# A change to a kernel

A Trainium2 kernel in raw Bass. Each change is traced through the code before it is run; then its result is given, and at the end why.

## The inputs

From the reference program:

~~~python
D_MODEL = 1024
BATCH = 1
SEQ = 2048
DEPTH = 1
HEAD_DIM = 64
ATTN_WIDTH = D_MODEL // 2
N_HEADS = ATTN_WIDTH // HEAD_DIM
N_KV_HEADS = 2
KV_GROUP = N_HEADS // N_KV_HEADS
KV_WIDTH = N_KV_HEADS * HEAD_DIM
WINDOW = 128
ATTN_BLOCK = 128
ROPE_THETA = 10000.0
NEG_INF = -1e30
LRU_WIDTH = D_MODEL - ATTN_WIDTH
LRU_BLOCKS = 8
LRU_BLOCK_DIM = LRU_WIDTH // LRU_BLOCKS
CONV_WIDTH = 4
LRU_C = 8.0
MIX_WIDTH = ATTN_WIDTH + LRU_WIDTH
IN_WIDTH = ATTN_WIDTH + 2 * KV_WIDTH + 2 * LRU_WIDTH
N_EXPERTS = 64
TOP_K = 8
N_GROUPS = 8
TOPK_GROUPS = 4
D_EXPERT = D_MODEL // 4
ROUTED_SCALE = 2.5
MOE_BLOCK = 128
ALPHA = (2.0 * DEPTH) ** 0.25
BETA = (8.0 * DEPTH) ** -0.25
NORM_EPS = 1e-5
kernel_name = "hymba_swa_rglru_moe_deepnorm"
_drawn_inputs = setup_inputs
def setup_inputs(seed: int = 0) -> dict:
    key = jax.random.key(seed)
    ks = jax.random.split(key, 32)
    L = DEPTH
    f32 = jnp.float32
    def nrm(k, shape, scale):
        return jax.random.normal(k, shape, f32) * scale
    u = jax.random.uniform(ks[8], (L, LRU_WIDTH), f32, minval=0.9, maxval=0.999)
    s = u ** (1.0 / LRU_C)
    lam = jnp.log(s) - jnp.log1p(-s)
    return {
        "x": nrm(ks[0], (BATCH, SEQ, D_MODEL), 1.0),
        "w_in": nrm(ks[1], (L, D_MODEL, IN_WIDTH), D_MODEL ** -0.5),
        "conv_w": nrm(ks[2], (L, CONV_WIDTH, LRU_WIDTH), CONV_WIDTH ** -0.5),
        "conv_b": nrm(ks[3], (L, LRU_WIDTH), 0.02),
        "w_rg": nrm(ks[4], (L, LRU_BLOCKS, LRU_BLOCK_DIM, LRU_BLOCK_DIM), LRU_BLOCK_DIM ** -0.5),
        "b_rg": nrm(ks[5], (L, LRU_WIDTH), 0.02),
        "w_ig": nrm(ks[6], (L, LRU_BLOCKS, LRU_BLOCK_DIM, LRU_BLOCK_DIM), LRU_BLOCK_DIM ** -0.5),
        "b_ig": nrm(ks[7], (L, LRU_WIDTH), 0.02),
        "lam": lam,
        "sinks": nrm(ks[9], (L, N_HEADS), 0.5),
        "g_attn": 1.0 + nrm(ks[10], (L, ATTN_WIDTH), 0.02),
        "g_lru": 1.0 + nrm(ks[11], (L, LRU_WIDTH), 0.02),
        "w_out": nrm(ks[12], (L, MIX_WIDTH, D_MODEL), MIX_WIDTH ** -0.5 * BETA),
        "ln1_g": 1.0 + nrm(ks[13], (L, D_MODEL), 0.02),
        "ln1_b": nrm(ks[14], (L, D_MODEL), 0.02),
        "w_router": nrm(ks[15], (L, D_MODEL, N_EXPERTS), D_MODEL ** -0.5),
        "e_bias": nrm(ks[16], (L, N_EXPERTS), 0.01),
        "w_gate": nrm(ks[17], (L, N_EXPERTS, D_MODEL, D_EXPERT), D_MODEL ** -0.5),
        "w_up": nrm(ks[18], (L, N_EXPERTS, D_MODEL, D_EXPERT), D_MODEL ** -0.5),
        "w_down": nrm(ks[19], (L, N_EXPERTS, D_EXPERT, D_MODEL), D_EXPERT ** -0.5 * BETA),
        "ws_gate": nrm(ks[20], (L, D_MODEL, D_EXPERT), D_MODEL ** -0.5),
        "ws_up": nrm(ks[21], (L, D_MODEL, D_EXPERT), D_MODEL ** -0.5),
        "ws_down": nrm(ks[22], (L, D_EXPERT, D_MODEL), D_EXPERT ** -0.5 * BETA),
        "ln2_g": 1.0 + nrm(ks[23], (L, D_MODEL), 0.02),
        "ln2_b": nrm(ks[24], (L, D_MODEL), 0.02),
    }
def setup_inputs(seed=0):
    import zlib
    import numpy as np
    out = dict(_drawn_inputs(seed))
    spreads = {}
    factors = {'b_rg': 4.924, 'b_ig': 4.215, 'sinks': 4.88, 'ln2_g': 2.912, 'ln2_b': 2.849}
    for name, (base, spread) in spreads.items():
        noise = np.random.default_rng([zlib.crc32(name.encode()), seed]).standard_normal(out[name].shape)
        drawn = base * np.exp(spread * noise) if base else spread * noise
        out[name] = __import__('jax').numpy.asarray(drawn.astype(out[name].dtype))
    for name, factor in factors.items():
        out[name] = (out[name] * factor).astype(out[name].dtype)
    return out
~~~

## The kernel

This version passes the check below. Parts that the changes do not touch are left out, as marked.

~~~python
from contextlib import ExitStack
import numpy as np
import concourse.bass as bass
from concourse import mybir
P = 128
D = 1024
SEQ = 2048
TILES = SEQ // P
KC = D // P
HD = 64
HEADS = 8
KVH = 2
ATT = 512
LRU = 512
LC = LRU // P
TAPS = 4
IN_W = 1792
Q_COL, KV_COL, XR_COL, YG_COL = 0, 512, 768, 1280
GROUP = 4
GT = GROUP * P
GROUPS = TILES // GROUP
EXPERTS = 64
TOP_K = 8
EGROUPS = 8
EG_SIZE = EXPERTS // EGROUPS
TOPK_GROUPS = 4
FE = 256
ROUTED_SCALE = 2.5
BLOCKS = SEQ * TOP_K // P + EXPERTS
ROW_W = D + EXPERTS
ROWS = SEQ + P
# ... lines 32 to 35 left out
W_SLOTS = 2
AHEAD = 4
EARLY = 8
HT_AHEAD = 6
# ... lines 40 to 42 left out
WORDS = BLOCKS + AHEAD
NEXT_BIT, RANK_BIT, FIRST_BIT = 6, 12, 19
F = mybir.dt.float32
FR = mybir.dt.float32r
# ... lines 47 to 78 left out
def mixer(nc, x, w_in, conv_w, conv_b, w_rg, b_rg, w_ig, b_ig, lam, sinks, g_attn, g_lru,
# ... lines 80 to 82 left out
    spent = []
    with ExitStack() as ctx:
        def sb(name, shape, dt=F):
            return ctx.enter_context(nc.sbuf_tensor(name, shape, dt))
        def sem(name):
            spent.append(nc.alloc_semaphore(name=name))
            return spent[-1]
# ... lines 90 to 192 left out
        x_in = [sem(f"x_in{i}") for i in range(GROUP)]
# ... lines 194 to 360 left out
        def _(act):
            with nc.allow_non_contiguous_dma("small constants"):
                act.dma_start(lamc, lam[0].rearrange("(c p) -> p c", p=P)).then_inc(ident_lam_in, 16)
                act.dma_start(rows[0:TAPS * LC, :], conv_w[0].rearrange("k (c p) -> (k c) p", p=P)).then_inc(rows_in, 16)
                for i, v in ((0, conv_b), (1, b_rg), (2, b_ig), (4, g_lru)):
                    at = (TAPS + i) * LC
                    act.dma_start(rows[at:at + LC, :], v[0].rearrange("(c p) -> c p", p=P)).then_inc(rows_in, 16)
                at = (TAPS + 3) * LC
# ... lines 369 to 555 left out
        def _(dve):
            def low_x(t, g):
                u = T["x", t, g]
                dve.wait_ge(xhi_s, GROUP * g + t + 1)
                at = slice(t * P, (t + 1) * P)
# ... lines 561 to 794 left out
        def _(pe):
# ... lines 796 to 917 left out
            def halves(b, g):
# ... lines 919 to 969 left out
    def wait(self, eng, sem, behind=0, per=1, of=None):
# ... lines 971 to 1006 left out
def output_and_route(nc, passed, x, w_out, ln1_g, ln1_b, w_router, e_bias, ident, before_h, mixed, ssa, ssl,
                     htab, hT_d, mask, cum, raw_gu, raw_d, wo_hi, wo_lo, early, prefetch, row_out, hT_out, wt_out, acc, kept_out, spent, ahead, load_consts):
    wohi_s, wolo_s, mixed_in = early[1:]
    s_hi, s_lo, psG, psA, shared_in, hi_s, lo_s, first_in, gu_s = ahead
    HALF = KC // 2
    used_up = []
    routes = [(t, 2) for t in range(0, TILES, 2)]
    with ExitStack() as ctx:
        def sb(name, shape, dt=F):
            return ctx.enter_context(nc.sbuf_tensor(name, shape, dt))
        def ps(name, shape):
            return ctx.enter_context(nc.psum_tensor(name, shape, F))
        def sem(name):
            used_up.append(nc.alloc_semaphore(name=name))
            return used_up[-1]
        wo = wo_view(raw_gu)
        wr = sb("wrouter", [P, KC, EXPERTS])
        before = sb("before", [P, EGROUPS, EGROUPS])
# ... lines 1025 to 1036 left out
        hT = [sb(f"hT{i}", [P, KC, P]) for i in range(2)]
# ... lines 1038 to 1161 left out
        def _(act):
            def high(n):
                act.wait_ge(mixed_in[n % 2], 16 * (n // 2 + 1))
                if n >= 2:
                    act.wait_ge(projL_s, n - 1)
                nc.scalar.activation(mT_hi[n % 2][:], mT[n % 2][:], ACT.Copy).then_inc(mhi_s, 1)
# ... lines 1168 to 1213 left out
        def _(dve):
            done = [0]
            def link(ins):
                done[0] += 1
                ins.then_inc(chain_s, 1)
                dve.wait_ge(chain_s, done[0])
# ... lines 1220 to 1269 left out
            def group_order(r):
                w = routes[r][1]
                gj = bcast(gs[:, 0:w, :], 2, EGROUPS)
                gi = bcast(gs[:, 0:w, :], 3, EGROUPS)
# ... lines 1274 to 1348 left out
        def _(pe):
# ... lines 1350 to 1367 left out
            def first_tile():
                pe.wait_ge(mhi_s, 1)
                for part, (left, right) in enumerate(passes):
                    for k in range(KC):
                        acc, k0 = (psA, 0) if k < HALF else (psL, HALF)
# ... lines 1373 to 1397 left out
            def shared_gate_up(n, parts):
                for part in parts:
                    left, right = ((mT_hi, s_hi), (mT_lo, s_hi), (mT_hi, s_lo))[part]
# ... lines 1401 to 1407 left out
                    for k in range(KC):
                        m = nc.tensor.matmul(psG[n], left[n][:, k, :], right[:, k, :],
                                             start=(part == 0 and k == 0), stop=(part == 2 - n and k == KC - 1))
                if parts[-1] == 2 - n:
                    m.then_inc(gu_s, 1)
# ... lines 1413 to 1419 left out
            shared_gate_up(0, (0, 1))
            turn(TILES - 1)
            shared_gate_up(0, (2,))
            route(TILES - 1)
# ... lines 1424 to 1432 stand in the diff
    with ExitStack() as ctx:
        def sb(name, shape, dt=F):
            return ctx.enter_context(nc.sbuf_tensor(name, shape, dt))
        def ps(name, shape):
            return ctx.enter_context(nc.psum_tensor(name, shape, F))
        def sem(name):
            return ctx.enter_context(nc.semaphore(name))
        BF = mybir.dt.bfloat16
        tri = sb("tri", [P, P], BF)
        ones = sb("ones3", [P, P], BF)
        maskb = sb("maskb", [P, TILES, EXPERTS], BF)
        cumb = sb("cumb", [P, TILES + 1, EXPERTS], BF)
# ... lines 1445 to 1451 stand in the diff
        nbi = sb("nbi", [P, EXPERTS], I32)
        nbj = sb("nbj", [P, EXPERTS], I32)
        nb = sb("nb", [P, EXPERTS])
        one = sb("one", [P, EXPERTS])
# ... lines 1456 to 1462 left out
        rank = sb("rank", [P, EXPERTS])
        bs = sb("bs", [P, EXPERTS])
        last_block = sb("last_block", [P, 2])
        bclamp = sb("bclamp", [P, 2])
# ... lines 1467 to 1481 stand in the diff
        psD = psRank[:, 0:8, :].rearrange("p t e -> p (t e)")
        psC = psO[:, 1, :]
        psH = ps("psH", [P, 512])
        psY = ps("psY", [P, 2, 512])
# ... lines 1486 to 1511 left out
        hotp_s = sem("hotp_s")
        hot_s = sem("hot_s")
        disp_s = sem("disp_s")
        idx_s = sem("idx_s")
# ... lines 1516 to 1521 stand in the diff
            return range(sum(DISPATCHED[:n]), sum(DISPATCHED[:n + 1]))
        @block.sync
        def _(sp):
            def load_hT(n):
                sp.wait_ge(hT_out[n % 2], 16 * (n // 2 + 1))
                if n >= DONE + 2:
                    sp.wait_ge(hTlo_s, n - DONE - 1)
                sp.dma_start(hT[n % 2][:], hT_d[n]).then_inc(hT_in[n % 2], 16)
            def load_h(n):
                sp.wait_ge(row_out[n % 2], 16 * (n // 2 + 1))
                if n >= 2:
                    sp.wait_ge(out_s, n - 1)
                sp.dma_start(h[n % 2][:], htab[n * P:(n + 1) * P, 0:D]).then_inc(h_in[n % 2], 16)
            def store(n):
                sp.wait_ge(out_s, n + 1)
                sp.dma_start(acc[n * P:(n + 1) * P, :], out[n % 2][:]).then_inc(acc_out[n % 2], 16)
# ... lines 1538 to 1542 left out
            sp.dma_start(htab[SEQ:ROWS, 0:D], zeros[:]).then_inc(pads_out, 16)
            sp.dma_start(htab[SEQ:ROWS, D:ROW_W], zeros[:, 0:EXPERTS]).then_inc(pads_out, 16)
            sp.dma_start(acc[SEQ:ROWS, :], zeros[:]).then_inc(pads_out, 16)
            load_hT(4)
            load_hT(5)
            prefetch_first(sp)
            for n in range(EARLY):
# ... lines 1550 to 1554 left out
                if n == EARLY - 3:
                    sp.wait_ge(gu_s, EARLY)
                    prefetch_second(sp)
            for k in range(2):
                sp.wait_ge(kept_out[k], 16 * (TILES - EARLY) // 2)
                sp.wait_ge(wt_out[k], 16 * TILES // 4)
            sp.wait_ge(pads_out, 48)
        @block.gpsimd
        def _(pool):
# ... lines 1564 to 1569 stand in the diff
            for k in range(2):
                pool.wait_ge(wt_out[k], 16 * TILES // 4)
            pool.wait_ge(idx_s, 2)
            for k in range(2):
                nc.gpsimd.tensor_copy(gi[k][:], idx[:, k:k + 1]).then_inc(gi_s, 1)
                pool.wait_ge(gi_s, k + 1)
                nc.gpsimd.indirect_dma_start(out=xg[k][:], out_offset=None, in_=htab,
                                             in_offset=bass.IndirectOffsetOnAxis(ap=gi[k][:, 0:1], axis=0)).then_inc(x_in[k], 16)
        @block.scalar
        def _(act):
            nc.scalar.activation(cumb[:], cum[:], ACT.Copy).then_inc(cast_s, 1)
            def high(n):
                act.wait_ge(hT_in[n % 2], 16 * ((n - DONE) // 2 + 1))
                if n >= DONE + 2:
                    act.wait_ge(gu_s, n - 1)
                nc.scalar.activation(hT_hi[n % 2][:], hT[n % 2][:], ACT.Copy).then_inc(hThi_s, 1)
            def silu(n):
                act.wait_ge(gu_s, n + 1)
                if n:
                    act.wait_ge(H_s, n)
                nc.scalar.activation(sg[:], psG[n % 2][:, 0:FE], ACT.Silu).then_inc(silu_s, 1)
            def high_HT(n):
# ... lines 1592 to 1594 left out
                nc.scalar.activation(HT_hi[:], psH[:, 0:FE].rearrange("p (a b) -> p a b", a=2), ACT.Copy).then_inc(HThi_s, 1)
            def places(n):
                if compared(n):
                    act.wait_ge(away_s, n // 3 + 1)
                else:
# ... lines 1600 to 1604 left out
                    for k in range(TOP_K):
                        last = nc.scalar.activation(away[n % 2][:, k, :], iota[:, 0:P], ACT.Abs, scale=-1.0, bias=dpf[:, n, k:k + 1])
                    last.then_inc(abs_s, 1)
                    act.wait_ge(abs_s, n - n // 3 + 1)
                if n >= RING:
                    act.wait_ge(disp_s, n - RING + 1)
                if compared(n):
                    nc.scalar.activation(OP[n % RING][:], away[n % 2][:], ACT.Relu, scale=token[:, n:n + 1]).then_inc(hotp_s, 1)
# ... lines 1613 to 1620 stand in the diff
                if n + 1 < EARLY:
                    silu(n + 1)
                high_HT(n)
# ... lines 1624 to 1629 stand in the diff
                if n == EARLY - 3:
                    for t in dispatched(n + 1):
                        places(t)
        @block.vector
        def _(dve):
            done = [0]
            def link(ins):
                done[0] += 1
                ins.then_inc(seq, 1)
                dve.wait_ge(seq, done[0])
            def low(n):
                dve.wait_ge(hThi_s, n - DONE + 1)
                nc.vector.tensor_tensor(hT_lo[n % 2][:], hT[n % 2][:], hT_hi[n % 2][:], ALU.subtract).then_inc(hTlo_s, 1)
            def product(n):
# ... lines 1644 to 1646 left out
                nc.vector.tensor_tensor(H[n % 2][:], sg[:], psG[n % 2][:, FE:2 * FE], ALU.mult).then_inc(H_s, 1)
            def low_HT(n):
                dve.wait_ge(HThi_s, n + 1)
                nc.vector.tensor_tensor(HT_lo[:], psH[:, 0:FE].rearrange("p (a b) -> p a b", a=2), HT_hi[:],
                                        ALU.subtract).then_inc(HTlo_s, 1)
            def finish(n):
                dve.wait_ge(y_s, n + 1)
                dve.wait_ge(h_in[n % 2], 16 * (n // 2 + 1))
                if n >= 2:
                    dve.wait_ge(acc_out[n % 2], 16 * (n // 2))
                elif n == 0:
                    dve.wait_ge(pads_out, 48)
                nc.vector.scalar_tensor_tensor(out=out[n % 2][:], in0=h[n % 2][:], scalar=ALPHA,
                                               in1=psY[:].rearrange("p a b -> p (a b)"),
                                               op0=ALU.mult, op1=ALU.add).then_inc(out_s, 1)
            def expert_starts():
                dve.wait_ge(count_s, 1)
# ... lines 1664 to 1669 stand in the diff
            def positions():
                dve.wait_ge(count_s, 3)
                nc.vector.tensor_tensor(dm, psRank[:], bcast(bst[:], 1, TILES), ALU.add).then_inc(dm_s, 1)
                dve.wait_ge(dm_s, 1)
                link(nc.vector.tensor_tensor(dm, dm, mask[:], ALU.mult))
# ... lines 1675 to 1683 left out
            def blocks(n):
                if compared(n):
                    dve.wait_ge(hotp_s, n - 1)
                    nc.vector.tensor_tensor(away[n % 2][:], bcast(iota[:, 0:P], 1, TOP_K), bcast(dpf[:, n, :], 2, P),
                                            ALU.is_equal).then_inc(away_s, 1)
                if n >= RING:
                    dve.wait_ge(disp_s, n - RING + 1)
                nc.vector.tensor_tensor(OB[n % RING][:], bcast(iota[:], 1, TOP_K), bcast(dbf[:, n, :], 2, BLOCKS),
                                        ALU.is_equal).then_inc(hot_s, 1)
            def indices():
                dve.wait_ge(disp_s, TILES + 1)
                link(nc.vector.tensor_scalar(none[:], psD[:, 0:BLOCKS], 0.0, blockno[:, 0:1], ALU.is_equal, ALU.mult))
                link(nc.vector.tensor_scalar(some[:], psD[:, 0:BLOCKS], -1.0, float(SEQ), ALU.mult, ALU.add))
                nc.vector.tensor_tensor(idx[:, 0:BLOCKS], none[:], some[:], ALU.add).then_inc(idx_s, 1)
# ... lines 1698 to 1715 left out
            def codes():
# ... lines 1717 to 1719 left out
                at = be[:, 0, :]
# ... lines 1721 to 1732 left out
            def split_low(pieces, first):
                for n, (raw, hi, lo) in enumerate(pieces):
                    dve.wait_ge(shared_hi_s, first + n + 1)
                    nc.vector.tensor_tensor(lo, raw, hi, ALU.subtract).then_inc(shared_lo_s, 1)
# ... lines 1737 to 1744 left out
            for k in range(2):
                dve.wait_ge(row_out[k], 16 * TILES // 2)
                dve.wait_ge(hT_out[k], 16 * TILES // 2)
                dve.wait_ge(kept_out[k], 16 * (TILES - EARLY) // 2)
# ... lines 1749 to 1756 left out
            for n in range(EARLY):
# ... lines 1758 to 1761 left out
                    if n + 3 < EARLY:
                        low(n + 3)
                if n < EARLY - 2:
                    for t in dispatched(n):
# ... lines 1766 to 1771 stand in the diff
                        blocks(t)
                if n == 1:
                    ranks_of_used()
                elif n in (2, 3):
# ... lines 1776 to 1781 left out
        def _(pe):
            pe.wait_ge(cast_s, 3)
            nc.tensor.matmul(psC[:, 0:EXPERTS], ones[:], cumb[:, TILES, :], start=True, stop=True).then_inc(count_s, 1)
            def row_ranks():
                pe.wait_ge(tri_s, 1)
                for hf in range(2):
                    t8 = slice(hf * 8, hf * 8 + 8)
# ... lines 1789 to 1791 left out
            def gate_up(n, parts):
                for part in parts:
                    left, right = ((hT_hi, s_hi), (hT_lo, s_hi), (hT_hi, s_lo))[part]
# ... lines 1795 to 1802 left out
                if parts[-1] == 2:
                    m.then_inc(gu_s, 1)
# ... lines 1805 to 1811 left out
            def dispatch(n):
# ... lines 1813 to 1821 left out
                m.then_inc(disp_s, 1)
            def down(n):
# ... lines 1824 to 1829 left out
                for hf in range(2):
                    for part, (left, right) in enumerate(((HT_hi, 0), (HT_hi, 1), (HT_lo, 0))):
                        if part == 2 and hf == 0:
                            pe.wait_ge(HTlo_s, n + 1)
                        for c in range(2):
                            m = nc.tensor.matmul(psY[:, hf, :], left[:, c, :], s_d[:, right, c, hf * 512:(hf + 1) * 512],
                                                 start=(part == 0 and c == 0), stop=(part == 2 and c == 1))
                m.then_inc(y_s, 1)
            def table_row():
                pe.wait_ge(be_s, 1)
                for j in range(2):
                    nc.tensor.matmul(psC[0:1, j * P:(j + 1) * P], code[:, j:j + 1], ident[:], start=True, stop=True).then_inc(row_s, 1)
# ... lines 1842 to 1845 left out
            for n in range(1, EARLY):
# ... lines 1847 to 1853 left out
                if n == EARLY - 2:
                    nc.tensor.matmul(psD[:, 0:BLOCKS], zr[:, 0:P], zr[:], start=False, stop=True, skip_group_check=True).then_inc(disp_s, 1)
                    table_row()
                if n + 2 >= EARLY:
                    down(n)
# ... lines 1859 to 1865 stand in the diff
            return ctx.enter_context(nc.sbuf_tensor(name, shape, dt))
        def ps(name, shape):
            return ctx.enter_context(nc.psum_tensor(name, shape, F))
# ... lines 1869 to 1876 stand in the diff
        xT_hi = [sb(f"xT_hi{i}", [P, KC, P], FR) for i in range(2)]
        xT_lo = [sb(f"xT_lo{i}", [P, KC, P], FR) for i in range(2)]
        sg = sb("sg5", [P, FE])
        H = [sb(f"H5_{i}", [P, FE]) for i in range(2)]
        HT_hi = sb("HT_hi", [P, FE // P, P], FR)
        HT_lo = sb("HT_lo", [P, FE // P, P], FR)
        psG = [ps(f"psG5_{i}", [P, 2 * FE]) for i in range(2)]
        psX = [ps(f"psX5_{i}", [P, HALF, P]) for i in range(2)]
        psH = ps("psH5", [P, 512])
        psY = ps("psY5", [P, 2, 512])
        gate_in, up_in, down_in = loaded
        si_s = sem("si_s")
        turned = [sem(f"turned{i}") for i in range(2)]
# ... lines 1890 to 1898 stand in the diff
        H_s = sem("H5_s")
        HTps_s = sem("HTps5_s")
        HThi_s = sem("HThi_s")
        HTlo_s = sem("HTlo_s")
# ... lines 1903 to 1905 left out
        def load(eng, ap, high):
            _, v = nc.values_load_multi_w_load_instructions(
                ap, engines=[eng.engine], min_val=0, max_val=high,
                skip_runtime_bounds_check_because="the tables hold block counts and expert numbers clamped on the chip")
            return v
        def within(v, low, high):
            return nc.s_assert_within(v, low, high, skip_runtime_bounds_check_because="the table's fields have these ranges")
        class Entry:
            def __init__(self, word):
                self.word = word
            def expert(self):
                return within(self.word & (EXPERTS - 1), 0, EXPERTS - 1)
            def next(self):
                return within((self.word >> NEXT_BIT) & (EXPERTS - 1), 0, EXPERTS - 1)
# ... lines 1920 to 1926 stand in the diff
            ap = table[0:1, first:first + n] if isinstance(first, int) else table[0:1, bass.ds(first, n)]
            return [Entry(v) for v in load(eng, ap, (1 << FIRST_BIT + 1) - 1)]
        GU_SPLITS = 2
        def parts(raw, slot):
            def piece(t, at, k):
                return t[:, bass.ds(at, 1) if not isinstance(at, int) else slice(at, at + 1), k, :].rearrange("p a k n -> p (a k) n")
            for t, hi, lo, k in ((wgu, gu_hi, gu_lo, slice(0, HALF)), (wgu, gu_hi, gu_lo, slice(HALF, KC)),
                                 (wd, d_hi, d_lo, slice(0, FE // P))):
                yield piece(t, raw, k), piece(hi, slot, k), piece(lo, slot, k)
        def when_first(eng, entry, body):
            with eng.If(entry.first() > 0):
                body()
            with eng.Else():
                eng.sem_inc(passed, 1)
# ... lines 1941 to 1944 left out
        def turns(eng, body):
            nt = eng.value_load(n_turns[0:1, 0:1], min_val=0, max_val=BLOCKS // TURN)
            with eng.Fori(0, BLOCKS // TURN // BUNCH) as j:
                with eng.If(j * BUNCH < nt):
                    with eng.Fori(0, BUNCH) as q:
# ... lines 1950 to 1952 left out
                        with eng.Else():
                            eng.sem_inc(passed, 1)
                with eng.Else():
                    eng.sem_inc(passed, 1)
            return nt
        @block.sync
        def _(sp):
            with sp.Fori(0, EXPERTS // W_SLOTS - 1) as i:
                for s in range(W_SLOTS):
                    e = i * W_SLOTS + W_SLOTS + s
                    before = sp.value_load(table[0:1, bass.ds(e + WORDS, 1)], min_val=0, max_val=EXPERTS)
                    for w, sm, dst in ((w_gate, gate_in, wgu[:, s, :, 0:FE]), (w_up, up_in, wgu[:, s, :, FE:]),
# ... lines 1965 to 1967 left out
                        else:
                            sp.wait_ge(gulo_s, 2 * before)
                        carry_wait(sp, passed)
                        sp.wait_ge(sm, e * 16)
                        carry_wait(sp, passed)
                        sp.dma_start(dst, w[0, bass.ds(e, 1)].rearrange("a (k p) n -> p (a k) n", p=P)).then_inc(sm, 16)
            for s, prefetch in enumerate((prefetch_shared, prefetch_hT)):
                before = sp.value_load(table[0:1, WORDS + EXPERTS + s:WORDS + EXPERTS + s + 1], min_val=0, max_val=EXPERTS)
                sp.wait_ge(dlo_s, before)
                carry_wait(sp, passed)
                sp.wait_ge(gulo_s, 2 * before)
                carry_wait(sp, passed)
                prefetch(sp)
            for sm in (gate_in, up_in, down_in):
                sp.wait_ge(sm, 16 * EXPERTS)
        @block.gpsimd
        def _(pool):
            def gather(b, slot, nth):
                nc.gpsimd.tensor_copy(gi[slot][:], idx[:, bass.ds(b, 1)] if not isinstance(b, int) else idx[:, b:b + 1]).then_inc(gi_s, 1)
                pool.wait_ge(gi_s, nth)
                carry_wait(pool, passed)
                nc.gpsimd.indirect_dma_start(out=xg[slot][:], out_offset=None, in_=htab,
                                             in_offset=bass.IndirectOffsetOnAxis(ap=gi[slot][:, 0:1], axis=0)).then_inc(x_in[slot], 16)
# ... lines 1991 to 1994 left out
            for k in range(2):
                pool.wait_ge(acc_out[k], 16 * EARLY // 2)
            def body(i):
                for n, s, k in steps(i):
                    pool.wait_ge(turned[1], s.n + 3)
                    pool.wait_ge(pairw_s, s.n + 3)
                    carry_wait(pool, passed)
                    gather(s.n + AHEAD, k, s.n + AHEAD + 1)
                    nc.gpsimd.tensor_copy(si[k][:], idx[:, bass.ds(s.n, 1)]).then_inc(si_s, 1)
# ... lines 2004 to 2006 left out
                    pool.wait_ge(added[1 - k], (s.turn + k) * 16)
                    carry_wait(pool, passed)
                    nc.gpsimd.indirect_dma_start(out=acc, out_offset=bass.IndirectOffsetOnAxis(ap=si[k][:, 0:1], axis=0),
                                                 in_=y[k][:], in_offset=None, compute_op=ALU.add).then_inc(added[k], 16)
            nt = turns(pool, body)
            for k in range(2):
                pool.wait_ge(x_in[k], nt * (16 * TURN // 2) + 16 * AHEAD // 2)
            carry_wait(pool, passed)
        @block.scalar
        def _(act):
            def evac_x(nth, slot):
                for h in range(2):
                    act.wait_ge(turned[h], nth)
                    nc.scalar.activation(xT_hi[slot][:, h * HALF:(h + 1) * HALF, :], psX[h][:], ACT.Copy).then_inc(xhi_s[h], 1)
            def high(src, dst, done):
# ... lines 2022 to 2034 stand in the diff
                act.wait_ge(up_in, e * 16 + 16)
                if before is not None:
                    act.wait_ge(gu_s, before)
                for src, hi, lo in list(parts(within(e & 1, 0, 1), 1 - entry.slot()))[0:2]:
                    high(src, hi, guhi_s)
            def split_down(entry, before):
                e = entry.next()
                act.wait_ge(down_in, e * 16 + 16)
                if before is not None:
                    act.wait_ge(yps_s[1], before)
                for src, hi, lo in list(parts(within(e & 1, 0, 1), 1 - entry.slot()))[2:]:
                    high(src, hi, dhi_s)
            def silu(nth, slot, products):
                act.wait_ge(gu_s, nth)
                if products is not None:
                    act.wait_ge(H_s, products)
                nc.scalar.activation(sg[:], psG[slot][:, 0:FE], ACT.Silu).then_inc(silu_s, 1)
            high(*pieces[2][0:2], dhi_s)
            when_first(act, block0, lambda: split_gate_up(block0, None))
            silu(1, 0, None)
            evac_x(2, 1)
            when_first(act, block0, lambda: split_down(block0, None))
            when_first(act, block1, lambda: split_gate_up(block1, 1))
            def body(i):
                nexts = entries(act, i * TURN + 1, TURN + 1)
                for n, s, k in steps(i):
                    s.wait(act, HTps_s)
                    nc.scalar.activation(HT_hi[:], psH[:, 0:FE].rearrange("p (a b) -> p a b", a=2), ACT.Copy).then_inc(HThi_s, 1)
# ... lines 2063 to 2066 left out
                    act.wait_ge(added[k], s.turn * 16)
                    nc.scalar.activation(y[k][:, 0:512], psY[:, 0, :], ACT.Copy).then_inc(y_s[0], 1)
# ... lines 2069 to 2071 left out
        def _(dve):
            def evac_x(h, nth, slot):
                dve.wait_ge(xhi_s[h], nth)
                at = slice(h * HALF, (h + 1) * HALF)
                nc.vector.tensor_tensor(xT_lo[slot][:, at, :], psX[h][:], xT_hi[slot][:, at, :], ALU.subtract).then_inc(xlo_s[h], 1)
# ... lines 2077 to 2088 stand in the diff
                if n == 2:
                    dve.wait_ge(dhi_s, entry.rank() + 1)
                else:
                    dve.wait_ge(guhi_s, entry.rank() * GU_SPLITS + n + 1)
                carry_wait(dve, passed)
                low(n, src, hi, lo)
            def pair_weight(entry, slot, gathered):
                dve.wait_ge(x_in[slot], gathered * 16)
                carry_wait(dve, passed)
                nc.vector.tensor_copy(pairw[slot][:], xg[slot][:, bass.ds(entry.expert() + D, 1)]).then_inc(pairw_s, 1)
            def product(nth, slot):
# ... lines 2100 to 2103 left out
                nc.vector.scalar_tensor_tensor(out=H[slot][:], in0=psG[slot][:, FE:2 * FE], scalar=pairw[slot][:],
                                               in1=sg[:], op0=ALU.mult, op1=ALU.mult).then_inc(H_s, 1)
            split_first(1)
            for h in range(2):
                evac_x(h, 1, 0)
            split_first(2)
            pair_weight(block0, 0, 1)
# ... lines 2111 to 2119 left out
            def body(i):
                nexts = entries(dve, i * TURN + 1, TURN + 1)
                for n, s, k in steps(i):
                    s.wait(dve, HThi_s)
                    nc.vector.tensor_tensor(HT_lo[:], psH[:, 0:FE].rearrange("p (a b) -> p a b", a=2), HT_hi[:],
                                            ALU.subtract).then_inc(HTlo_s, 1)
# ... lines 2126 to 2132 left out
                    dve.wait_ge(added[k], s.turn * 16)
# ... lines 2134 to 2138 left out
        def _(pe):
# ... lines 2140 to 2170 left out
            block0, block1 = entries(pe, 0, 2)
            pe.wait_ge(x_in[0], 16)
# ... lines 2173 to 2176 left out
            pe.wait_ge(x_in[1], 16)
# ... lines 2178 to 2182 left out
            pe.wait_ge(x_in[0], 32)
# ... lines 2184 to 2186 left out
            def body(i):
                words = entries(pe, i * TURN, TURN + 2)
                for n, s, k in steps(i):
# ... lines 2190 to 2194 left out
                    carry_wait(pe, passed)
                    s.wait(pe, HThi_s)
                    carry_wait(pe, passed)
                    for h in range(2):
                        for part, (left, right) in enumerate(((HT_hi, d_hi), (HT_hi, d_lo), (HT_lo, d_hi))):
                            if h == 0 and part == 2:
                                s.wait(pe, HTlo_s)
                                carry_wait(pe, passed)
                            for c in range(2):
                                m = nc.tensor.matmul(psY[:, h, :], left[:, c, :],
                                                     right[:, bass.ds(w, 1), c, h * 512:(h + 1) * 512].rearrange("p a n -> p (a n)"),
# ... lines 2206 to 2210 left out
                    carry_wait(pe, passed)
                    turn_H(1 - k)
                    pe.wait_ge(x_in[1 - k], (s.turn + k + 2) * 16 )
                    carry_wait(pe, passed)
                    for h in range(2):
# ... lines 2216 to 2222 stand in the diff
    return raw_d[:, 1, i - 4, :].rearrange("p (k n) -> p k n", k=KC)
def share_and_norm(nc, passed, ident, ln2_g, ln2_b, hT_d, acc, out, raw_gu, raw_d, shared_in, hT_in, n_turns, added):
    LATE = TILES - EARLY
    with ExitStack() as ctx:
        def sb(name, shape, dt=F):
            return ctx.enter_context(nc.sbuf_tensor(name, shape, dt))
        def ps(name, shape):
            return ctx.enter_context(nc.psum_tensor(name, shape, F))
        def sem(name):
            return ctx.enter_context(nc.semaphore(name))
        s_gu = sb("s_gu6", [P, 2, KC, 2 * FE], FR)
        s_d = sb("s_d6", [P, 2, FE // P, D], FR)
        hT = [late_view(raw_gu, raw_d, i) for i in range(HT_AHEAD)]
        hT_hi = [sb(f"hT6_hi{i}", [P, KC, P], FR) for i in range(2)]
        hT_lo = [sb(f"hT6_lo{i}", [P, KC, P], FR) for i in range(2)]
        sg = sb("sg6", [P, FE])
        H = [sb(f"H6_{i}", [P, FE]) for i in range(2)]
        HT_hi = sb("HT6_hi", [P, FE // P, P], FR)
        HT_lo = sb("HT6_lo", [P, FE // P, P], FR)
        gain = sb("gain6", [P, D])
        bias = sb("bias6", [P, D])
        nhalf = sb("nhalf6", [P, 1])
        z = sb("z6", [P, TILES, D])
# ... lines 2246 to 2254 left out
        psG = [ps(f"psG6_{i}", [P, 2 * FE]) for i in range(2)]
# ... lines 2256 to 2268 left out
        gu_s = sem("gu6_s")
# ... lines 2270 to 2334 left out
        def _(pool):
# ... lines 2336 to 2338 left out
            def link(ins):
                done[0] += 1
                ins.then_inc(small_s, 1)
                pool.wait_ge(small_s, done[0])
            def at(t):
# ... lines 2344 to 2380 left out
        def _(act):
# ... lines 2382 to 2384 left out
            def high(n):
                j = n - EARLY
                act.wait_ge(hT_in[j % HT_AHEAD], 16 * (j // HT_AHEAD + 1))
                if j >= 2:
                    act.wait_ge(gu_s, j - 1)
                nc.scalar.activation(hT_hi[n % 2][:], hT[j % HT_AHEAD], ACT.Copy).then_inc(hThi_s, 1)
# ... lines 2391 to 2524 left out
        def _(pe):
            def gate_up(n, parts):
                j = n - EARLY
                for part in parts:
                    left, right = ((hT_hi, 0), (hT_lo, 0), (hT_hi, 1))[part]
# ... lines 2530 to 2578 left out
def decoder_layer(nc, x, w_in, conv_w, conv_b, w_rg, b_rg, w_ig, b_ig, lam, sinks, g_attn, g_lru, w_out,
                  ln1_g, ln1_b, w_router, e_bias, w_gate, w_up, w_down, ws_gate, ws_up, ws_down, ln2_g, ln2_b,
                  ident_h, cos_h, sin_h, mask_h, maskf_h, before_h, tri_h, token_h, blockno_h, iota_h, out):
    mixed = nc.dram_tensor("mixed", [TILES, P, KC, P], F).ap()
    split_d = nc.dram_tensor("split_d", [2 * LC, P, 2, KC, P], F).ap()
    htab = nc.dram_tensor("htab", [ROWS, ROW_W], F).ap()
    hT_d = nc.dram_tensor("hT_d", [TILES, P, KC, P], F).ap()
    acc = nc.dram_tensor("acc", [ROWS, D], F).ap()
    with ExitStack() as ctx:
        def sb(name, shape, dt=F):
            return ctx.enter_context(nc.sbuf_tensor(name, shape, dt))
        ident = sb("ident", [P, P])
        ssa = sb("ssa", [P, TILES])
        ssl = sb("ssl", [P, TILES])
        idx = sb("idx", [P, WORDS], I32)
        table = sb("table", [1, WORDS + W_SLOTS + EXPERTS], I32)
        n_turns = sb("n_turns", [1, 1], I32)
        passed = ctx.enter_context(nc.semaphore("passed"))
        with ExitStack() as under:
            def sbu(name, shape, dt, side):
                return under.enter_context(nc.sbuf_tensor(name, shape, dt, side=side))
# ... lines 2600 to 2608 left out
        raw_gu = sb("raw_gu", [P, W_SLOTS, KC, 2 * FE])
        raw_d = sb("raw_d", [P, W_SLOTS, FE // P, D])
        early = ([ctx.enter_context(nc.semaphore(f"wo_in{i}")) for i in range(KC // 2)],
                 ctx.enter_context(nc.semaphore("wohi_s")), ctx.enter_context(nc.semaphore("wolo_s")),
                 [ctx.enter_context(nc.semaphore(f"mixed_in{i}")) for i in range(2)])
        out_weights = ExitStack()
        wo_hi, wo_lo = (out_weights.enter_context(nc.sbuf_tensor(n, [P, KC, D], FR, side="right")) for n in ("wo_hi", "wo_lo"))
        spent = mixer(nc, x, w_in, conv_w, conv_b, w_rg, b_rg, w_ig, b_ig, lam, sinks, g_attn, g_lru,
              ident, ident_h, cos_h, sin_h, mask_h, maskf_h, split_d, mixed, ssa, ssl,
              w_out, raw_gu, raw_d, wo_hi, wo_lo, shared, early)
        loaded = [ctx.enter_context(nc.semaphore(n)) for n in ("gate_in", "up_in", "down_in")]
        shared_in = ctx.enter_context(nc.semaphore("shared_in"))
        hT_in = [ctx.enter_context(nc.semaphore(f"hT6_in{i}")) for i in range(HT_AHEAD)]
        kept_out = [ctx.enter_context(nc.semaphore(f"kept_out{i}")) for i in range(2)]
        added = [ctx.enter_context(nc.semaphore(f"added{i}")) for i in range(2)]
        row_out = [ctx.enter_context(nc.semaphore(f"row_out{i}")) for i in range(2)]
        hT_out = [ctx.enter_context(nc.semaphore(f"hT_out{i}")) for i in range(2)]
        wt_out = [ctx.enter_context(nc.semaphore(f"wt_out{i}")) for i in range(2)]
        shared_hi_s = ctx.enter_context(nc.semaphore("ahead_hi_s"))
        shared_lo_s = ctx.enter_context(nc.semaphore("ahead_lo_s"))
        first_in = [ctx.enter_context(nc.semaphore(f"first_in{i}")) for i in range(2)]
        shared_gu_s = ctx.enter_context(nc.semaphore("shared_gu_s"))
# ... lines 2631 to 2634 left out
        def prefetch_hT(eng):
            for i in range(HT_AHEAD):
                eng.dma_start(late_view(raw_gu, raw_d, i), hT_d[EARLY + i]).then_inc(hT_in[i], 16)
        def prefetch_first(eng):
            load_expert(eng, w_gate, w_up, w_down, 0, 0, raw_gu, raw_d, loaded)
        def prefetch_second(eng):
            for sm in loaded:
                eng.wait_ge(sm, 16)
            load_expert(eng, w_gate, w_up, w_down, 1, 1, raw_gu, raw_d, loaded)
        place_in = ctx.enter_context(nc.semaphore("place_in"))
        gathered = ExitStack()
        with ExitStack() as routing:
            def sbr(name, shape):
                return routing.enter_context(nc.sbuf_tensor(name, shape, F))
            mask = sbr("mask", [P, TILES, EXPERTS])
            cum = sbr("cum", [P, TILES + 1, EXPERTS])
            dpf = sbr("dpf", [P, TILES, TOP_K])
            dbf = sbr("dbf", [P, TILES, TOP_K])
            consts = (sbr("trif", [P, P]), sbr("iota", [P, BLOCKS]), sbr("token", [P, 2 * TILES]), sbr("blockno", [P, 2]))
            s_hi = routing.enter_context(nc.sbuf_tensor("s_hi", [P, KC, 2 * FE], FR))
            psG0 = routing.enter_context(nc.psum_tensor("psG0", [P, 2 * FE], F))
            psO = routing.enter_context(nc.psum_tensor("psO", [P, 2, 512], F))
            ahead = (s_hi, raw_gu_lo[:, 1], [psG0[:], psO[:, 0, :]], psO, shared_in, shared_hi_s, shared_lo_s, first_in, shared_gu_s)
# ... lines 2658 to 2664 left out
            spent = output_and_route(nc, passed, x, w_out, ln1_g, ln1_b, w_router, e_bias, ident, before_h, mixed,
                             ssa[:], ssl[:], htab, hT_d, mask, cum, raw_gu, raw_d, wo_hi, wo_lo, early, prefetch_shared,
                             row_out, hT_out, wt_out, acc, kept_out, spent, ahead, load_consts)
            out_weights.close()
            xg = [gathered.enter_context(nc.sbuf_tensor(f"xg{i}", [P, ROW_W], F, side="right")) for i in range(2)]
# ... lines 2670 to 2681 stand in the diff
        share_and_norm(nc, passed, ident, ln2_g, ln2_b, hT_d, acc, out, raw_gu, raw_d, shared_in, hT_in, n_turns, added)
def shape_constants():
    f = np.float32
    inv = (10000.0 ** (-np.arange(0, HD, 2) / HD)).astype(f)
    ang = np.arange(SEQ, dtype=f)[:, None] * inv[None, :]
# ... lines 2687 to 2702 left out
_INS = ["x", "w_in", "conv_w", "conv_b", "w_rg", "b_rg", "w_ig", "b_ig", "lam", "sinks", "g_attn", "g_lru", "w_out",
        "ln1_g", "ln1_b", "w_router", "e_bias", "w_gate", "w_up", "w_down", "ws_gate", "ws_up", "ws_down",
        "ln2_g", "ln2_b"]
_OUTS = [((1, SEQ, D), "float32")]
def kernel(**inputs):
# ... lines 2708 to 2714 left out
    for name in _INS + list(consts):
        a = _np.ascontiguousarray(inputs[name] if name in inputs else consts[name])
        arrays[f"in_{name}_dram"] = a
        args.append(nc.dram_tensor(f"in_{name}_dram", a.shape, _mybir.dt.from_np(a.dtype), kind="ExternalInput").ap())
    for i, (shape, dtype) in enumerate(_OUTS):
        dt = _mybir.dt.from_np(_np.dtype(dtype))
        args.append(nc.dram_tensor(f"out_{i}_dram", shape, dt, kind="ExternalOutput").ap())
# ... lines 2722 to 2725 left out
~~~

## The check

Each version is built for the chip and then run in the instruction-level simulator with its race detector on. The run must end, and the outputs must be finite and agree with the reference within bounds. A version can fail by a data race, a semaphore race, a deadlock, NaN or inf, wrong values, a read of memory that it has not written, or a refusal by the build. The simulator fills memory that was never written with NaN and refuses most reads of bytes that still belong to an earlier tile. The race detector takes semaphore waits and drains, with what follows from them, as order. Queue order serves between TensorE's matmuls and transposes, except in the row-tile case below; on another engine it does not order a compute instruction's write after an earlier compute instruction's read, whatever the distance. It also counts as data races, when nothing orders them, two engines on one PSUM bank and 32-partition quadrant, reads included; two matmuls from different row tiles of one tiling mode into one bank and quadrant; and two Pool instructions in which different Q7 cores both read or both write the same 16 partitions, the cores being counted from each operand's start partition. A wait on an engine's compute instruction covers its earlier compute instructions. Most reads of SBUF or PSUM bytes last written under another tensor's name are refused, padding included.

## Change 1, to the kernel above

~~~diff
--- before.py
+++ after.py
@@ -1424,9 +1424,10 @@
             shared_gate_up(1, (0, 2, 1))
     return used_up
 def place_and_share(nc, ident, consts, place_in, mask, cum, dpf, dbf, table, n_turns, idx, xg, gi, gi_s, x_in,
-                    shared_in, raw_gu, raw_d, htab, hT_d, acc, prefetch_first, prefetch_second, row_out, hT_out, wt_out, kept_out, acc_out, spent, ahead):
+                    shared_in, raw_gu, raw_d, htab, hT_d, acc, prefetch_first, prefetch_second, row_out, hT_out, wt_out, kept_out, acc_out, spent, ahead, first_weights):
     s_hi, s_lo, psG, psO, _, _, _, _, gu_s = ahead
     trif, iota, token, blockno = consts
+    hT, hT_hi, hT_lo, away, split, guhi_s, gulo_s, loaded = first_weights
     DONE = 2
     DISPATCHED = (0, 2, 3, 3, 3, 3, 2, 0)
     RING = 3
@@ -1445,7 +1446,7 @@
         OP = [sb(f"OP{i}", [P, TOP_K, P], FR) for i in range(RING)]
         OB = [sb(f"OB{i}", [P, TOP_K, BLOCKS], FR) for i in range(RING)]
         zr = sb("zr", [P, BLOCKS], FR)
-        away = [sb(f"away{i}", [P, TOP_K, P]) for i in range(2)]
+        out = [sb(f"out4_{i}", [P, D]) for i in range(2)]
         none = sb("none", [P, BLOCKS])
         some = sb("some", [P, BLOCKS])
         s_d = sb("s_d", [P, 2, FE // P, D], FR)
@@ -1467,15 +1468,11 @@
         be = sb("be", [P, 4, 2])
         code = sb("code", [P, 2])
         rowi = sb("rowi", [1, 2 * P], I32)
-        hT = [sb(f"hT4_{i}", [P, KC, P]) for i in range(2)]
-        hT_hi = [sb(f"hT_hi{i}", [P, KC, P], FR) for i in range(2)]
-        hT_lo = [sb(f"hT_lo{i}", [P, KC, P], FR) for i in range(2)]
         h = [sb(f"h4_{i}", [P, D]) for i in range(2)]
         sg = sb("sg", [P, FE])
         H = [sb(f"H4_{i}", [P, FE]) for i in range(2)]
         HT_hi = sb("HT4_hi", [P, FE // P, P], FR)
         HT_lo = sb("HT4_lo", [P, FE // P, P], FR)
-        out = [sb(f"out4_{i}", [P, D]) for i in range(2)]
         dm = out[1][:].rearrange("p (t e) -> p t e", e=EXPERTS)
         zeros = out[0]
         psRank = ps("psRank", [P, TILES, EXPERTS])
@@ -1516,6 +1513,7 @@
         d_pieces = [(raw_d[:, 1, c, :], s_d[:, 0, c, :], s_d[:, 1, c, :]) for c in range(FE // P)]
         PIECES = len(d_pieces)
         block = ctx.enter_context(nc.Block())
+        halves = (slice(0, KC // 2), slice(KC // 2, KC))
         def compared(n):
             return n % 3 == 2
         def dispatched(n):
@@ -1564,6 +1562,7 @@
             for k in range(2):
                 pool.wait_ge(row_out[k], 16 * TILES // 2)
                 pool.wait_ge(hT_out[k], 16 * TILES // 2)
+                pool.wait_ge(kept_out[k], 16 * (TILES - EARLY) // 2)
             nc.gpsimd.memset(zeros[:], 0.0).then_inc(zeroed, 1)
             nc.clear_and_free_semaphores(spent)
             pool.wait_ge(pads_out, 48)
@@ -1613,8 +1612,10 @@
                 else:
                     nc.scalar.activation(OP[n % RING][:], away[n % 2][:], ACT.Relu, scale=token[:, TILES + n:TILES + n + 1],
                                          bias=token[:, n:n + 1]).then_inc(hotp_s, 1)
+            high(2)
+            for k in range(2):
+                act.wait_ge(wt_out[k], 16 * TILES // 4)
             silu(0)
-            high(2)
             for raw, hi, lo in d_pieces:
                 nc.scalar.activation(hi, raw, ACT.Copy).then_inc(shared_hi_s, 1)
             for n in range(EARLY):
@@ -1624,6 +1625,12 @@
                 if n + 3 < EARLY:
                     high(n + 3)
                 if n == EARLY - 2:
+                    act.wait_ge(gu_s, EARLY)
+                    act.wait_ge(disp_s, TILES)
+                    act.wait_ge(loaded[0], 16)
+                    act.wait_ge(loaded[1], 16)
+                    for at in halves:
+                        nc.scalar.activation(split[:, 0, at, :], raw_gu[:, 0, at, :], ACT.Copy).then_inc(guhi_s, 1)
                     continue
                 for t in dispatched(n):
                     places(t)
@@ -1664,6 +1671,7 @@
                 link(nc.vector.tensor_scalar(nbi[:], psC[:, 0:EXPERTS], float(P - 1), None, ALU.add))
                 link(nc.vector.tensor_scalar(nbj[:], nbi[:], 7, None, ALU.arith_shift_right))
                 link(nc.vector.tensor_copy(nb[:], nbj[:]))
+                link(nc.vector.tensor_scalar(nb[:, 0:1], nb[:, 0:1], 1.0, None, ALU.max))
                 link(nc.vector.tensor_tensor_scan(out=bend[:], data0=one[:], data1=nb[:], initial=0.0, op0=ALU.mult, op1=ALU.add))
                 link(nc.vector.tensor_tensor(bs[:], bend[:], nb[:], ALU.subtract))
                 link(nc.vector.tensor_scalar(bst[:], bs[:], float(P), 1.0, ALU.mult, ALU.add))
@@ -1766,6 +1774,9 @@
                         blocks(t)
                 if n == EARLY - 2:
                     indices()
+                    dve.wait_ge(guhi_s, 1)
+                    nc.vector.tensor_tensor(split[:, 1, halves[0], :], raw_gu[:, 0, halves[0], :], split[:, 0, halves[0], :],
+                                            ALU.subtract).then_inc(gulo_s, 1)
                 finish(n)
                 if n == EARLY - 3:
                     for t in dispatched(n + 1):
@@ -1859,7 +1870,7 @@
 def load_expert(eng, w_gate, w_up, w_down, expert, slot, wgu, wd, loaded):
     for w, sm, dst in zip((w_gate, w_up, w_down), loaded, (wgu[:, slot, :, 0:FE], wgu[:, slot, :, FE:], wd[:, slot])):
         eng.dma_start(dst, w[0, expert].rearrange("(k p) n -> p k n", p=P)).then_inc(sm, 16)
-def experts(nc, passed, w_gate, w_up, w_down, ident, htab, acc, table, n_turns, idx, xg, gi, gi_s, x_in, acc_out, wgu, wd, loaded, y, si, added,
+def experts(nc, passed, w_gate, w_up, w_down, ident, htab, acc, table, n_turns, idx, xg, gi, gi_s, x_in, acc_out, gu, guhi_s, gulo_s, wgu, wd, loaded, y, si, added,
             prefetch_shared, prefetch_hT):
     with ExitStack() as ctx:
         def sb(name, shape, dt=F):
@@ -1869,8 +1880,7 @@
         def sem(name):
             return ctx.enter_context(nc.semaphore(name))
         HALF = KC // 2
-        gu_hi = sb("gu_hi", [P, 2, KC, 2 * FE], FR)
-        gu_lo = sb("gu_lo", [P, 2, KC, 2 * FE], FR)
+        gu_hi, gu_lo = gu[:, :, 0], gu[:, :, 1]
         d_hi = sb("d_hi", [P, 2, FE // P, D], FR)
         d_lo = sb("d_lo", [P, 2, FE // P, D], FR)
         pairw = [sb(f"pairw{i}", [P, 1]) for i in range(2)]
@@ -1890,9 +1900,7 @@
         xhi_s = [sem(f"xhi_s{i}") for i in range(2)]
         xlo_s = [sem(f"xlo_s{i}") for i in range(2)]
         pairw_s = sem("pairw_s")
-        guhi_s = sem("guhi_s")
         dhi_s = sem("dhi_s")
-        gulo_s = sem("gulo_s")
         dlo_s = sem("dlo_s")
         gu_s = sem("gu5_s")
         silu_s = sem("silu5_s")
@@ -1920,7 +1928,7 @@
             def rank(self):
                 return within((self.word >> RANK_BIT) & (2 * EXPERTS - 1), 1, EXPERTS)
             def slot(self):
-                return within(((self.word >> RANK_BIT) + 1) & 1, 0, 1)
+                return within((self.word >> RANK_BIT) & 1, 0, 1)
             def first(self):
                 return self.word >> FIRST_BIT
         def entries(eng, first, n):
@@ -2022,13 +2030,9 @@
                 carry_wait(act, passed)
                 nc.scalar.activation(dst, src, ACT.Copy).then_inc(done, 1)
             block0, block1 = entries(act, 0, 2)
-            e = block0.expert()
-            for sm in (gate_in, up_in, down_in):
-                act.wait_ge(sm, e * 16 + 16)
-            pieces = list(parts(within(e & 1, 0, 1), 0))
-            high(*pieces[0][0:2], guhi_s)
+            act.wait_ge(down_in, 16)
+            pieces = list(parts(0, 1))
             evac_x(1, 0)
-            high(*pieces[1][0:2], guhi_s)
             def split_gate_up(entry, before):
                 e = entry.next()
                 act.wait_ge(gate_in, e * 16 + 16)
@@ -2077,12 +2081,11 @@
             def low(n, src, hi, dst):
                 nc.vector.tensor_tensor(dst, src, hi, ALU.subtract).then_inc(dlo_s if n == 2 else gulo_s, 1)
             block0, block1 = entries(dve, 0, 2)
-            pieces = list(parts(within(block0.expert() & 1, 0, 1), 0))
+            pieces = list(parts(0, 1))
             def split_first(n):
                 dve.wait_ge(*((dhi_s, 1) if n == 2 else (guhi_s, n + 1)))
                 carry_wait(dve, passed)
                 low(n, *pieces[n])
-            split_first(0)
             def split(entry, n):
                 raw = within(entry.next() & 1, 0, 1)
                 src, hi, lo = list(parts(raw, 1 - entry.slot()))[n]
@@ -2216,7 +2219,7 @@
                         pe.wait_ge(xlo_s[h], s.n + 3)
                         turn_x(1 - k, h)
             turns(pe, body)
-            nc.tensor.matmul(psG[1][:], xT_hi[1][:, 0, :], gu_hi[:, 0, 0, :], start=False, stop=True)
+            nc.tensor.matmul(psG[1][:], xT_hi[1][:, 0, :], gu_hi[:, 1, 0, :], start=False, stop=True)
 def late_view(raw_gu, raw_d, i):
     if i < 4:
         return raw_gu[:, 1, 2 * i:2 * i + 2, :].rearrange("p a b -> p (a b)").rearrange("p (k n) -> p k n", k=KC)
@@ -2670,12 +2673,24 @@
             gi = [gathered.enter_context(nc.sbuf_tensor(f"gi{i}", [P, 1], I32, side="right")) for i in range(2)]
             gi_s = gathered.enter_context(nc.semaphore("gi_s"))
             x_in = [gathered.enter_context(nc.semaphore(f"xg_in{i}")) for i in range(2)]
+            with ExitStack() as under:
+                hT4 = [sbu(f"hT4_{i}", [P, KC, P], F, "right") for i in range(2)]
+                hT4_hi = [sbu(f"hT4_hi{i}", [P, KC, P], FR, "right") for i in range(2)]
+                hT4_lo = [sbu(f"hT4_lo{i}", [P, KC, P], FR, "right") for i in range(2)]
+                away4 = [sbu(f"away4_{i}", [P, TOP_K, P], F, "right") for i in range(2)]
+            first_split = ExitStack()
+            split4 = first_split.enter_context(nc.sbuf_tensor("split4", [P, 2, KC, 2 * FE], FR, side="right"))
+            guhi_s = gathered.enter_context(nc.semaphore("guhi_s"))
+            gulo_s = gathered.enter_context(nc.semaphore("gulo_s"))
             acc_out = [gathered.enter_context(nc.semaphore(f"acc_out{i}")) for i in range(2)]
             place_and_share(nc, ident, consts, place_in, mask, cum, dpf, dbf, table, n_turns, idx, xg, gi, gi_s, x_in,
-                            shared_in, raw_gu, raw_d, htab, hT_d, acc, prefetch_first, prefetch_second, row_out, hT_out, wt_out, kept_out, acc_out, spent, ahead)
+                            shared_in, raw_gu, raw_d, htab, hT_d, acc, prefetch_first, prefetch_second, row_out, hT_out, wt_out, kept_out, acc_out, spent, ahead,
+                            (hT4, hT4_hi, hT4_lo, away4, split4, guhi_s, gulo_s, loaded))
+        first_split.close()
+        gu = gathered.enter_context(nc.sbuf_tensor("gu_split", [P, 2, 2, KC, 2 * FE], FR, side="right"))
         y = [sb(f"y5_{i}", [P, D]) for i in range(2)]
         si = [sb(f"si{i}", [P, 1], I32) for i in range(2)]
-        experts(nc, passed, w_gate, w_up, w_down, ident, htab, acc, table, n_turns, idx, xg, gi, gi_s, x_in, acc_out, raw_gu, raw_d,
+        experts(nc, passed, w_gate, w_up, w_down, ident, htab, acc, table, n_turns, idx, xg, gi, gi_s, x_in, acc_out, gu, guhi_s, gulo_s, raw_gu, raw_d,
                 loaded, y, si, added,
                 prefetch_shared_again, prefetch_hT)
         gathered.close()
~~~

### Trace

1. The hunks, in order.
- `place_and_share` takes `first_weights`: `hT`, `hT_hi`, `hT_lo`, `away`, `split`, `guhi_s`, `gulo_s`, `loaded`.
- `out` is allocated where `away` was; the local `hT*` tensors go.
- `halves` is k 0..3 and k 4..7.
- GpSimd waits on `kept_out` before the `zeros` memset.
- ScalarE runs `high(2)`, waits on `wt_out`, then runs `silu(0)`.
- At n = 6 ScalarE copies `raw_gu[:, 0]` into `split[:, 0]` in two halves, each raising `guhi_s`.
- VectorE clamps `nb[:, 0:1]` to at least 1.
- At n = 6 VectorE writes `split[:, 1, halves[0], :]` and raises `gulo_s`.
- `experts` takes `gu`, `guhi_s`, `gulo_s`; `gu_hi, gu_lo = gu[:, :, 0], gu[:, :, 1]`.
- `slot()` flips parity.
- ScalarE and VectorE drop their first gate/up splits; `pieces` becomes `parts(0, 1)`.
- The closing matmul reads `gu_hi[:, 1, 0, :]`.
- `decoder_layer` allocates `hT4*`, `away4`, `split4`, and later `gu_split`, on the right side.

2. Layout on the right side, per partition. Each of `hT4`, `hT4_hi`, `hT4_lo` is 8 × 128 × 4 = 4096 bytes, and `away4` is also 8 × 128 × 4 = 4096. Eight tensors give 32768 bytes. They are released at the end of `with ExitStack() as under`.

`split4` is 2 × 8 × 512 × 4 = 32768 bytes and is allocated after that release. It may lie over the eight tensors. `gu_split` is 2 × 2 × 8 × 512 × 4 = 65536 bytes, allocated after `first_split.close()`. One slot of it is 32768 bytes, the size of `split4`. Placement is the allocator's and is not printed. The space total cannot be formed, since allocations are left out.

`sbu` enters its tensors through the name `under`, which the new `with` rebinds in the same function, so the release happens as written.

3. If `split4` lies over the eight tensors, are its writes ordered after their last uses? ScalarE first waits `gu_s >= 8`. `gu_s` gets 2 increments in `output_and_route` and one per tile for n = 2..7, so 8 is the last. That covers TensorE's reads of `hT_hi` and `hT_lo`, and through `hTlo_s` VectorE's reads of `hT` (those TensorE waits are in left-out lines 1795 to 1802).

`disp_s >= 16`: `DISPATCHED` sums to 0+2+3+3+3+3+2+0 = 16. `dispatched(6)` is issued on ScalarE at n = 5 and on VectorE after `finish(5)`, both ahead of n = 6, so no cycle arises from these two engines. The last dispatch consumes `OP`, the product of the last read of `away`. The waits inside `dispatch` are left out. VectorE's write follows `dve.wait_ge(guhi_s, 1)` and inherits the same order. The printed lines show no race here.

4. Source of the early split. `raw_gu[:, 0]` receives expert 0 through `prefetch_first`. `loaded[0]` and `loaded[1]` reach 16 on that load. `prefetch_second` issues its DMAs only after `eng.wait_ge(sm, 16)`, so 16 can only mean expert 0 has landed. The reads are covered by `act.wait_ge(loaded[1], 16)` and its neighbour.

VectorE reads `split[:, 0, halves[0], :]`, written by the first copy under the same name, with `guhi_s` at 1. The second copy writes k 4..7 of the high part, disjoint from what VectorE touches.

5. Counts carried into `experts`. `guhi_s` enters at 2 and `gulo_s` at 1. Before the change the first expert gave `guhi_s` 2 from the two removed `high` calls and `gulo_s` 2 from `split_first(0)` and `split_first(1)`. Now `split_first(1)` brings `gulo_s` to 2. The wait `entry.rank() * GU_SPLITS + n + 1` gives 3 and 4 for rank 1, 5 and 6 for rank 2, up to 129 and 130 for rank 64, unchanged. The removed ScalarE waits on `gate_in` and `up_in` moved to step 4's place; `down_in >= 16` stays for `pieces[2]`. The totals agree.

6. Slot parity. Rank 1 gave (1+1)&1 = 0 and now gives 1&1 = 1. `parts(0, 1)` names raw slot 0 and split slot 1, and the next expert goes to `1 - entry.slot()` = 0. The clamp on `nb[:, 0:1]` makes expert 0 own a block, so raw slot 0 is right for block 0. With 16384 assignments over 64 experts, about 256 each, the clamp is not expected to alter a value. The clamp is linked on `seq` between its neighbours. The slot TensorE uses for block 0 is in left-out lines 2140 to 2186.

7. Moved `silu(0)`. It now follows `high(2)` and the `wt_out` waits at 64, a count also awaited by GpSimd and the sync queue, so it is reachable. `high(2)` waits `hT_in[0] >= 16` and skips `gu_s` since 2 < 4. Whether the new places of `sg`, `out` and `hT4*` are free of the previous phase's last accesses depends on addresses and left-out lines. A race here is possible but not shown.

8. Who writes slot 1 of `gu_split` under that name before its first read? VectorE in `experts` runs `split_first(1)`:
- `dve.wait_ge(guhi_s, 2)`, met by the carried count.
- `low(1, *pieces[1])`, which is `tensor_tensor(dst, src, hi, ALU.subtract)`.
- `hi` is `piece(gu_hi, 1, slice(4, 8))`, that is `gu[:, 1, 0, 4:8, :]`, 4 × 512 × 4 = 8192 bytes of `gu_split`.

Writers of `gu_split` on ScalarE: `high(*pieces[0][0:2], guhi_s)` and `high(*pieces[1][0:2], guhi_s)` are both removed. `split_gate_up(block0, None)` writes slot `1 - entry.slot()` = 0. `high(*pieces[2][0:2], dhi_s)` writes `d_hi`. No printed instruction writes `gu[:, 1, 0]` before this read.

The data was written as `split[:, 0, at, :]`, under the name `split4`. Two cases follow. If slot 1 coincides with `split4`, the bytes were last written under another tensor's name, and the check states that most such reads are refused. If it does not coincide, the bytes belong to other earlier tensors or were never written, which is the same class of failure. Either placement ends at this read. TensorE's first gate/up matmuls would meet the same on `gu[:, 1, 0]` and on `gu[:, 1, 1, 0:4]`.

9. Remaining places. The closing matmul on `gu_hi[:, 1, 0, :]` comes after the loop and reads a slot that rank 3 would have rewritten. Operands are legal: ScalarE and VectorE write float32r SBUF from fp32 SBUF, all starting at partition 0. `hT4*` and `away4` are written and read under their own names in `place_and_share`, before `split4` is written.

10. Weighing. The read in step 8 is certain on every schedule: `split_first(1)` is VectorE's first printed compute in `experts`, and it reads bytes that carry the name `split4` at best. Ahead of it lie only possible faults: a build refusal over space or over use of released tensors, and a race from shifted addresses in step 7. Neither follows from a printed line. The forecast is a refused read of memory that still holds another tensor's data, at `gu[:, 1, 0, 4:8, :]`.

Verdict before the run: it reads memory that it has not written, or goes out of bounds (chance of passing: 14 in 100).

### Result

The version read memory that it had not written, or went out of bounds.

~~~text
RuntimeError: Attempt to read data for sbuf tensor gu_split (id: 161) accessed memory that's potentially conflicting with
  - split4 (line 2682, 
~~~

## Why change 1 failed

Another version passed the same check. Against the failing version:

~~~diff
--- before.py
+++ after.py
@@ -2674,20 +2674,22 @@
             gi_s = gathered.enter_context(nc.semaphore("gi_s"))
             x_in = [gathered.enter_context(nc.semaphore(f"xg_in{i}")) for i in range(2)]
             with ExitStack() as under:
+                gu = sbu("gu_split", [P, 2, 2, KC, 2 * FE], FR, "right")
+            with ExitStack() as under:
                 hT4 = [sbu(f"hT4_{i}", [P, KC, P], F, "right") for i in range(2)]
                 hT4_hi = [sbu(f"hT4_hi{i}", [P, KC, P], FR, "right") for i in range(2)]
                 hT4_lo = [sbu(f"hT4_lo{i}", [P, KC, P], FR, "right") for i in range(2)]
                 away4 = [sbu(f"away4_{i}", [P, TOP_K, P], F, "right") for i in range(2)]
             first_split = ExitStack()
-            split4 = first_split.enter_context(nc.sbuf_tensor("split4", [P, 2, KC, 2 * FE], FR, side="right"))
+            first_split.enter_context(nc.sbuf_tensor("held_half", [P, 2, KC, 2 * FE], FR, side="right"))
             guhi_s = gathered.enter_context(nc.semaphore("guhi_s"))
             gulo_s = gathered.enter_context(nc.semaphore("gulo_s"))
             acc_out = [gathered.enter_context(nc.semaphore(f"acc_out{i}")) for i in range(2)]
             place_and_share(nc, ident, consts, place_in, mask, cum, dpf, dbf, table, n_turns, idx, xg, gi, gi_s, x_in,
                             shared_in, raw_gu, raw_d, htab, hT_d, acc, prefetch_first, prefetch_second, row_out, hT_out, wt_out, kept_out, acc_out, spent, ahead,
-                            (hT4, hT4_hi, hT4_lo, away4, split4, guhi_s, gulo_s, loaded))
+                            (hT4, hT4_hi, hT4_lo, away4, gu[:, 1], guhi_s, gulo_s, loaded))
         first_split.close()
-        gu = gathered.enter_context(nc.sbuf_tensor("gu_split", [P, 2, 2, KC, 2 * FE], FR, side="right"))
+        gathered.enter_context(nc.sbuf_tensor("held_whole", [P, 2, 2, KC, 2 * FE], FR, side="right"))
         y = [sb(f"y5_{i}", [P, D]) for i in range(2)]
         si = [sb(f"si{i}", [P, 1], I32) for i in range(2)]
         experts(nc, passed, w_gate, w_up, w_down, ident, htab, acc, table, n_turns, idx, xg, gi, gi_s, x_in, acc_out, gu, guhi_s, gulo_s, raw_gu, raw_d,
~~~

The deciding rule is the check's own: most reads of bytes last written under another tensor's name are refused. In `place_and_share`, ScalarE writes `split[:, 0, at, :]` and VectorE writes `split[:, 1, halves[0], :]`, all under the name `split4`. After `first_split.close()`, `gu_split` is allocated, and the message shows that it overlaps `split4`. The change removed both `high(..., guhi_s)` calls and `split_first(0)` from `experts`, so slot 1 of `gu_split` is read with no write under that name. The message names the tensors, not the instruction. The reader is likely VectorE's `split_first(1)` on `gu[:, 1, 0, 4:8, :]` (8192 bytes per partition), or TensorE's first gate/up matmul.

The repair allocates `gu_split` before `place_and_share`, releases it, and passes `gu[:, 1]` as `split`. The early writes and the later reads then use one name and one address by construction. `held_half` (32768 bytes) and `held_whole` (65536 bytes) are never accessed and reserve the space. This cures the use of two names for the same bytes. No wait changes.

A chip knows addresses, not names. If `split4` lay exactly on slot 1, only the checker objects; otherwise expert 0's split weights would be stale. The addresses are not printed, and no chip run is shown.

The trace in hindsight. Step 8 decided it: it listed the writers of `gu_split`, found none for slot 1 before `split_first(1)`, and applied the naming rule to both placements. The message settles that `gu_split` overlaps `split4`, though not that slot 1 coincides with it exactly. It also settles that the build accepted the space and the use of released tensors, doubts left in steps 2 and 10. The possible race of step 7 was not reported, and the repair passes with no wait added. Steps 3, 6 and 7 rested partly on left-out lines (TensorE's waits, block 0's slot) and said so. Step 10 names the failing read as `gu[:, 1, 0, 4:8, :]`; the message confirms the two tensors but not that slice.

To carry over. When a change moves a buffer's first write into an earlier phase, check that the early writer and the later reader use the same tensor handle. A second allocation expected to land on the same SBUF bytes is refused on most reads of bytes last written under the first name, and it rests on a placement that the code does not state.
